# A change to a kernel

A Trainium2 kernel in raw Bass. Each change is traced through the code before it is run; then its result is given, and at the end why.

## The inputs

From the reference program:

~~~python
D_MODEL = 1024
BATCH = 1
SEQ = 512
DEPTH = 2
CHUNK = 64
N_MIXERS = 2
POOL_WINDOWS = (2, 4, 8, 16)
N_POOL_GROUPS = len(POOL_WINDOWS)
POOL_GROUP_DIM = D_MODEL // N_POOL_GROUPS
SGU_BLOCK = 128
SGU_GROUPS = 4
SGU_DIM = D_MODEL
SGU_GROUP_DIM = SGU_DIM // SGU_GROUPS
N_MEM = 256
MEM_HEADS = 4
MEM_HEAD_DIM = D_MODEL // MEM_HEADS
D_FF = 4 * D_MODEL
EPS = 1e-6
N_A_LAYERS = (DEPTH + 1) // 2
N_B_LAYERS = DEPTH // 2
kernel_name = "hybrid_pool_sgu_memory_trunk"
_drawn_inputs = setup_inputs
def setup_inputs(seed: int = 0) -> dict:
    key = jax.random.key(seed)
    ks = jax.random.split(key, 24)
    f32 = jnp.float32
    def nrm(k, shape, scale):
        return jax.random.normal(k, shape, f32) * scale
    def gain(k, shape):
        return 1.0 + 0.05 * jax.random.normal(k, shape, f32)
    out_scale = 0.5
    return {
        "x": jax.random.normal(ks[0], (BATCH, SEQ, D_MODEL), f32),
        "mem": jax.random.normal(ks[1], (BATCH, N_MEM, D_MODEL), f32),
        "norm_mix_g": gain(ks[2], (DEPTH, D_MODEL)),
        "norm_mem_g": gain(ks[3], (DEPTH, D_MODEL)),
        "norm_memkv_g": gain(ks[4], (DEPTH, D_MODEL)),
        "norm_ffn_g": gain(ks[5], (DEPTH, D_MODEL)),
        "final_norm_g": gain(ks[6], (D_MODEL,)),
        "pool_w": nrm(ks[7], (N_A_LAYERS, N_POOL_GROUPS, POOL_GROUP_DIM, POOL_GROUP_DIM), POOL_GROUP_DIM ** -0.5),
        "pool_scale": 0.5 + 0.05 * jax.random.normal(ks[8], (N_A_LAYERS, D_MODEL), f32),
        "sgu_w_in": nrm(ks[9], (N_B_LAYERS, D_MODEL, 2 * SGU_DIM), D_MODEL ** -0.5),
        "sgu_ln_g": gain(ks[10], (N_B_LAYERS, SGU_DIM)),
        "sgu_ln_b": nrm(ks[11], (N_B_LAYERS, SGU_DIM), 0.02),
        "sgu_w_s": nrm(ks[12], (N_B_LAYERS, SGU_GROUPS, SGU_BLOCK, SGU_BLOCK), 0.5 * SGU_BLOCK ** -0.5),
        "sgu_b_s": gain(ks[13], (N_B_LAYERS, SGU_GROUPS, SGU_BLOCK)),
        "sgu_w_out": nrm(ks[14], (N_B_LAYERS, SGU_DIM, D_MODEL), out_scale * SGU_DIM ** -0.5),
        "mem_w_q": nrm(ks[15], (DEPTH, D_MODEL, D_MODEL), D_MODEL ** -0.5),
        "mem_w_kv": nrm(ks[16], (DEPTH, D_MODEL, 2 * D_MODEL), D_MODEL ** -0.5),
        "mem_w_o": nrm(ks[17], (DEPTH, D_MODEL, D_MODEL), out_scale * D_MODEL ** -0.5),
        "ffn_w1": nrm(ks[18], (DEPTH, D_MODEL, D_FF), D_MODEL ** -0.5),
        "ffn_w2": nrm(ks[19], (DEPTH, D_FF, D_MODEL), out_scale * D_FF ** -0.5),
    }
def setup_inputs(seed=0):
    import zlib
    import numpy as np
    out = dict(_drawn_inputs(seed))
    spreads = {}
    factors = {'norm_mem_g': 8.0, 'norm_memkv_g': 8.0, 'sgu_ln_g': 8.0, 'sgu_ln_b': 8.0, 'sgu_b_s': 4.402}
    for name, (base, spread) in spreads.items():
        noise = np.random.default_rng([zlib.crc32(name.encode()), seed]).standard_normal(out[name].shape)
        drawn = base * np.exp(spread * noise) if base else spread * noise
        out[name] = __import__('jax').numpy.asarray(drawn.astype(out[name].dtype))
    for name, factor in factors.items():
        out[name] = (out[name] * factor).astype(out[name].dtype)
    return out
~~~

## The kernel

This version passes the check below. Parts that the changes do not touch are left out, as marked.

~~~python
import numpy as np
import concourse.bass as bass
from concourse import mybir
F32 = mybir.dt.float32
F32R = mybir.dt.float32r
ALU = mybir.AluOpType
ACT = mybir.ActivationFunctionType
AX_X = mybir.AxisListType.X
P = 128
D = 1024
S = 512
NMEM = 256
HEADS = 4
FF = 4096
GROUPS = 4
KT = D // P
ST = S // P
NT = NMEM // P
FB = FF // D
EPS = 1e-6
# ... lines 21 to 23 left out
RING = 4
AHEAD = RING - 1
# ... lines 26 to 30 left out
PARTS = (("k0", 8), ("v0", 4), ("pool", 2), ("v0b", 4), ("q0", 8), ("o0", 8), ("f0", 64),
# ... lines 32 to 34 left out
    at, base = 0, {}
# ... lines 36 to 39 left out
class Numbers:
    def __init__(self):
        self.bank = {}
# ... lines 43 to 46 left out
        self.ready = {}
        self.used = {}
        self.hi = {}
        self.lo = {}
        self.z = {}
        self.count = {"bank": 0, "ready": 0, "hi": 0, "lo": 0, "z": 0}
        self.chunk = chunk_bases()
        self.walk()
    def add(self, key, *kinds, at=None):
        maps = {"bank": self.bank, "ready": self.ready, "hi": self.hi, "lo": self.lo, "z": self.z}
        for kind in kinds:
            if kind == "bank":
                p = self.next if at is None else at
                if at is None:
                    self.next = (p + 1) % BANKS
                self.phys[key], self.prev[key] = p, self.user.get(p, -1) + 1
                self.user[p] = self.count["bank"]
            maps[kind][key] = self.count[kind]
            self.count[kind] += 1
    def tiles(self, name, n, *kinds):
# ... lines 67 to 81 left out
    def row_chunk(self, name, i, nt, *kinds):
        if i % 4 < 3:
            self.used[self.chunk[name] + i] = self.count["ready"]
            self.count["ready"] += 1
        else:
            for t in range(nt):
                self.add((name, i // 4 * nt + t), "bank", "ready", *kinds)
            self.used[self.chunk[name] + i] = self.count["ready"] - 1
    def walk(self):
# ... lines 91 to 105 left out
        for part in range(2):
# ... lines 107 to 123 left out
        self.tiles("sp", 8, "bank", "ready", "z", "hi", "lo")
# ... lines 125 to 128 left out
        for i in range(2):
            self.kv_chunk("v1", i, None)
        for j in range(4):
            self.add(("kT1", j), "bank", "ready", "hi", at=keys[j])
        for i in range(2, KT):
# ... lines 134 to 140 stand in the diff
        self.add(f"stat_mem_att{l}", "bank")
        for h in range(HEADS + 2):
            if h < HEADS:
                self.add((f"q{l}", 2 * h), "bank", "ready", "z", "hi", "lo")
            last = h == HEADS + 1
# ... lines 146 to 153 left out
                self.tiles(f"s{l}{h - 1}", 2, "bank", "ready")
# ... lines 155 to 160 left out
        for m in range(8):
            at = None if m < 2 else (first + 2 + m) % BANKS if m < 6 else None
            self.add((f"o{l}", m), "bank", "ready", at=at)
            self.used[self.chunk[f"o{l}"] + m] = self.ready[f"o{l}", m]
        self.tiles(f"xg_ffn{l}", KT, "hi", "lo")
        self.add(f"stat_ffn{l}", "bank")
# ... lines 167 to 178 stand in the diff
    place = [FIRST_SLOT]
    def at(offset, name, shape, dt=F32):
        return nc.alloc_sbuf_tensor_at(name, shape, dt, offset=offset)
    def region(nbytes):
        here = place[0]
        place[0] += nbytes + (-nbytes) % 64
        return here
    KB = 1024
    tile_bytes = KT * S * 4
# ... lines 188 to 194 stand in the diff
    v_raw = at(b_off, "v_raw", [P, ST, D])
    y_hi, y_lo = at(b_off, "y_hi", [P, ST, D], F32R), at(b_off + tile_bytes, "y_lo", [P, ST, D], F32R)
    mem_raw = at(b_off + tile_bytes, "mem_raw", [P, KT, NMEM])
    w_raw = at(region(RING * 4 * KB), "w_raw", [P, RING, 1024])
    w_hi = at(region(RING * 4 * KB), "w_hi", [P, RING, 1024], F32R)
# ... lines 200 to 210 left out
    p_off = region(16 * KB)
    probs = at(p_off, "probs", [P, ST, NMEM])
    pt_hi, pt_lo = at(p_off + 8 * KB, "pt_hi", [P, NT, S], F32R), at(p_off + 12 * KB, "pt_lo", [P, NT, S], F32R)
    ln_gain, ln_bias = at(p_off, "ln_gain", [P, D]), at(p_off + 4 * KB, "ln_bias", [P, D])
# ... lines 215 to 220 stand in the diff
    k_tok = at(p_off + 8 * KB, "k_tok", [P, NT, D])
    z_off = region(4 * KB)
    z = at(z_off, "z", [P, 2, S])
    warm = at(z_off, "warm", [P, S], F32R)
    sq = at(region(4 * KB), "sq", [P, 2, S])
    rstd = at(region(2 * KB), "rstd", [P, S])
    band_hi = at(region(GROUPS * 2 * BAND * 4), "band_hi", [P, GROUPS, 2, BAND], F32R)
    edge_lo = at(region(GROUPS * PAD * 4), "edge_lo", [P, GROUPS, PAD], F32R)
    ssq = at(region(2 * KB), "ssq", [P, S])
    x2 = at(region(2 * KB), "x2", [P, S])
    diag = at(region(2 * KB), "diag", [P, ST, P])
    ident = at(region(512), "ident", [P, P])
    ones = at(region(512), "ones", [P, P])
    gains = at(region(len(GAINS) * 8 * 4), "gains", [P, len(GAINS) * 8])
    eps = at(region(64), "eps", [P, 1])
    sd = at(region(64), "sd", [P, ST])
# ... lines 237 to 245 left out
    ssq_tok = at(region(64), "ssq_tok", [P, ST])
    row_sum = at(region(64), "row_sum", [P, ST])
    r_sum = at(region(64), "r_sum", [P, ST])
    bn = at(region(ST * 2 * 6 * 4), "bn", [P, ST, 2, 6])
# ... lines 250 to 255 stand in the diff
        return nc.alloc_semaphore(name)
    w_loaded = [sem(f"w_loaded{i}") for i in range(RING)]
    consts_loaded = [sem(f"consts_loaded{i}") for i in range(2)]
    mem_loaded = [sem(f"mem_loaded{i}") for i in range(len(MEM_PIECES) + 1)]
# ... lines 260 to 264 left out
    out_stored = sem("out_stored")
    whi_ready = sem("whi_ready")
    wlo_ready = sem("wlo_ready")
    psum_ready = sem("psum_ready")
    taken = sem("taken")
# ... lines 270 to 275 left out
    lo_ready = sem("lo_ready")
    sq_ready = sem("sq_ready")
    squares_ready = sem("squares_ready")
    ssq_step = sem("ssq_step")
    sums_ready = sem("sums_ready")
# ... lines 281 to 291 left out
    gelu_ready = sem("gelu_ready")
    ln_step = sem("ln_step")
    sdln_ready = sem("sdln_ready")
    norm_ready = sem("norm_ready")
# ... lines 296 to 302 stand in the diff
    def row_gain(c):
        for name, first, l in (("k0", 0, 0), ("v0", 0, 0), ("v0b", 4, 0), ("k1", 0, 1), ("v1", 0, 1)):
            n = dict(PARTS)[name]
            if C[name] <= c < C[name] + n:
                return gain(f"kv{l}", c - C[name] + first)
        return 1.0
    def bank(key):
        return ps[N.phys[key]][:, :]
    with nc.Block() as block:
        @block.sync
        def _(sp):
            def load(c, slot):
                sp.dma_start(w_raw[:, slot, :], weights[c]).then_inc(w_loaded[slot], 16)
            def mem_piece(i):
                k = slice(*MEM_PIECES[i])
                sp.dma_start(mem0_raw[:, k, :], mem_t[:, k, :]).then_inc(mem_loaded[i], 16)
            def x_half(half):
                k = slice(KT // 2 * half, KT // 2 * (half + 1))
                sp.dma_start(x[:, k, :], x_t[:, k, :]).then_inc(x_loaded[half], 16)
            def rows_half(half):
                t = slice(ST // 2 * half, ST // 2 * (half + 1))
                sp.dma_start(x_tok[:, t, :], x_rows[:, t, :]).then_inc(rows_loaded[half], 16)
            def next_load(c):
                sp.wait_ge(wlo_ready, c - RING + 1)
# ... lines 327 to 346 left out
            with sp.Fori(3, rounds) as i:
                for slot in range(RING):
                    sp.wait_ge(wlo_ready, RING * i + slot - RING + 1)
                    load(RING * i + slot, slot)
# ... lines 351 to 360 stand in the diff
                slot = c % RING
                if b is None:
                    if c >= CHUNKS:
                        return
                    if c >= RING:
                        act.wait_ge(psum_ready, N.used[c - RING] + 1)
                    act.wait_ge(w_loaded[slot], 16 * (c // RING + 1))
                else:
                    act.wait_ge(psum_ready, N.used[c - RING] + 1 + 16 * b)
                    act.wait_ge(w_loaded[slot], 16 * (c // RING + 1) + 64 * b)
                act.activation(w_hi[:, slot, :], w_raw[:, slot, :], ACT.Copy, scale=row_gain(c) if b is None else 1.0).then_inc(whi_ready, 1)
            def hi(dst, src, scale=1.0):
                act.activation(dst, src, ACT.Copy, scale=scale).then_inc(hi_ready, 1)
            def root(n, src, dst, nt, wait=True):
                if wait:
                    act.wait_ge(sums_ready, n if n else 1)
                act.activation(dst[:, 0:nt], src[:, 0:nt], ACT.Sqrt, bias=eps[:], scale=1.0 / D).then_inc(sd_ready, 1)
            def hi_residual_tile(xkey, g, m):
                act.wait_ge(taken, N.bank[xkey] + 1)
                hi(a_hi[:, m, :], x[:, m, :], gain(g, m))
            act.dma_start(gains[:], gains_d).then_inc(consts_loaded[0], 16)
# ... lines 382 to 385 left out
            def x_split(half):
                act.wait_ge(x_loaded[half], 16)
                for m in range(KT // 2 * half, KT // 2 * (half + 1)):
                    hi(a_hi[:, m, :], x[:, m, :], gain("mix0", m))
            def row_squares(t):
# ... lines 391 to 394 left out
                act.activation(squares[:].rearrange("p a s -> p (a s)"), x_tok[:, t, :], ACT.Square,
                               accum_out=ssq_tok[:, t:t + 1]).then_inc(rowstat_ready, 1)
# ... lines 397 to 451 left out
            def attention(l, stat):
# ... lines 453 to 462 left out
                for h in range(HEADS + 2):
# ... lines 464 to 471 left out
                    if 1 <= h <= HEADS:
                        for t in range(ST):
                            act.wait_ge(negmax_ready, 2 * (HEADS * l + h - 1) + t // 2 + 1)
                            act.activation(probs[:, t, :], bank((f"s{l}{h - 1}", t // 2))[:, t % 2 * NMEM:t % 2 * NMEM + NMEM],
                                           ACT.Exp, bias=neg_max[:, t:t + 1], scale=ATT_SCALE,
                                           accum_out=row_sum[:, t:t + 1]).then_inc(exp_ready, 1)
                    if h >= 2:
                        for j in range(2):
                            act.wait_ge(psum_ready, N.ready[f"pv{l}{h - 2}", j] + 1)
# ... lines 481 to 484 left out
            def mlp(l, stat):
                c = C[f"f{l}"]
                root(stat, bank(f"stat_ffn{l}"), sd, ST)
                with act.Fori(0, FB - 1) as b:
                    for m in range(8):
                        hi_weights(c + m + AHEAD, b)
                        act.wait_ge(sq_ready, 8 * FB * l + m + 1 + 8 * b)
# ... lines 492 to 495 left out
                for m in range(8):
                    hi_weights(c + m + AHEAD + 16 * b)
                    act.wait_ge(sq_ready, 8 * FB * l + m + 1 + 8 * b)
                    hi(b_hi[:, m, :], sq[:, m % 2, :])
                for m in range(8):
# ... lines 501 to 509 stand in the diff
            act.dma_start(ws_raw[:], ws_t).then_inc(sgu_loaded, 16)
            act.dma_start(bs[:], bs_d.partition_broadcast(P)).then_inc(sgu_loaded, 16)
            mlp(0, 3)
            act.dma_start(mem_raw[:], mem_t).then_inc(mem_loaded[3], 16)
            root(4, bank("stat_sgu"), sd, ST)
            for i in range(8):
                hi_weights(C["sv"] + i + AHEAD)
                if i % 4 == 3:
                    for t in range(ST):
                        r = i // 4 * 4 + t
                        act.wait_ge(psum_ready, N.ready["sv", r] + 1)
                        act.wait_ge(rtok_ready, 5)
                        act.activation(v_raw[:, t, i // 4 * 512:i // 4 * 512 + 512], bank(("sv", r)), ACT.Gelu_apprx_tanh,
                                       scale=r_tok[:, t:t + 1]).then_inc(gelu_ready, 1)
            act.wait_ge(ln_step, ST)
            act.activation(sd_ln[:], mv[:, :, 1], ACT.Sqrt, bias=eps[:]).then_inc(sdln_ready, 1)
            act.wait_ge(masked, 1)
            hi(ws_hi[:], ws_raw[:])
            for m in range(8):
                hi_weights(C["su"] + m + AHEAD)
                act.wait_ge(taken, N.bank["su", m] + 1)
# ... lines 531 to 535 left out
            act.wait_ge(psum_ready, N.ready["su", 7] + 1)
# ... lines 537 to 546 left out
            for i in range(KT):
                hi_weights(C["v1"] + i + RING)
                if i == 1:
                    for j in range(4):
                        act.wait_ge(psum_ready, N.ready["kT1", j] + 1)
                        hi(k_hi[:, 2 * j:2 * j + 2, :].rearrange("p k n -> p (k n)"), bank(("kT1", j)))
            for r in range(2 * NT):
                act.wait_ge(psum_ready, N.ready["v1", r] + 1)
                hi(v_hi[:, r // 2, r % 2 * 512:r % 2 * 512 + 512], bank(("v1", r)), r_mem[:, r // 2:r // 2 + 1])
            for m in range(8):
                if m:
# ... lines 558 to 565 stand in the diff
                if slot is None:
                    if c >= CHUNKS:
                        return
                    slot = c % RING
                dve.wait_ge(whi_ready, c + 1)
                g = row_gain(c) if isinstance(c, int) else 1.0
                if isinstance(g, float):
                    dve.tensor_tensor(w_lo[:, slot, :], w_raw[:, slot, :], w_hi[:, slot, :].bitcast(F32),
                                      ALU.subtract).then_inc(wlo_ready, 1)
                else:
                    dve.scalar_tensor_tensor(out=w_lo[:, slot, :], in0=w_raw[:, slot, :], scalar=g,
                                             in1=w_hi[:, slot, :].bitcast(F32), op0=ALU.mult,
                                             op1=ALU.subtract).then_inc(wlo_ready, 1)
            def lo(n, dst, src, hi_part):
# ... lines 580 to 585 left out
            def lo_residual(key, g, m):
                lo_scaled(N.hi[key, m], a_lo[:, m, :], x[:, m, :], gain(g, m), a_hi[:, m, :]).then_inc(lo_ready, 1)
            root_steps = [0]
            def reciprocal_root(out_ap, sd_ap, value, nt, ready):
                def step(ins):
                    root_steps[0] += 1
                    ins.then_inc(root_step, 1)
                    dve.wait_ge(root_step, root_steps[0])
                r0, t = root_0[:, 0:nt], root_t[:, 0:nt]
                step(dve.reciprocal(r0, sd_ap))
                step(dve.tensor_tensor(t, r0, r0, ALU.mult))
                step(dve.tensor_tensor(t, t, value, ALU.mult))
                step(dve.tensor_scalar(t, t, -0.5, 1.5, ALU.mult, ALU.add))
                dve.tensor_tensor(out_ap, r0, t, ALU.mult).then_inc(ready, 1)
# ... lines 600 to 606 left out
            def spread(n, key):
                token_root(n, bank(key), sd, r_tok, ST)
                for t in range(ST):
                    last = dve.tensor_scalar(diag[:, t, :], ident[:], r_tok[:, t:t + 1], None, ALU.mult)
                last.then_inc(diag_ready, 1)
                dve.wait_ge(bcast_ready, n - 1)
                dve.tensor_copy(rstd[:], bank(key)).then_inc(taken, 1)
                dve.wait_ge(taken, N.bank[key] + 1)
# ... lines 615 to 629 left out
            def values_lo(l):
                for r in range(2 * NT):
                    key = (f"v{l}", r)
                    cols = slice(r % 2 * 512, r % 2 * 512 + 512)
# ... lines 634 to 677 left out
            for n in range(8):
                cols = slice(n % 2 * 512, n % 2 * 512 + 512)
# ... lines 680 to 699 left out
            def attention(l, stat):
# ... lines 701 to 712 left out
                def softmax(h):
                    n = HEADS * l + h
                    for j in range(2):
# ... lines 716 to 720 left out
                        dve.tensor_scalar(neg_max[:, 2 * j:2 * j + 2], row_max[:, 2 * j:2 * j + 2], -ATT_SCALE, None,
                                          ALU.mult).then_inc(negmax_ready, 1)
# ... lines 723 to 725 left out
                    for t in range(ST):
                        ins = dve.tensor_scalar(probs[:, t, :], probs[:, t, :], r_sum[:, t:t + 1], None, ALU.mult)
                        if t % 2:
                            ins.then_inc(taken, 1)
                for h in range(HEADS + 2):
                    if h < HEADS:
                        q_tile(2 * h)
                    if h >= 2:
                        for j in range(NT):
                            key = (f"pT{l}{h - 2}", j)
                            lo(N.hi[key], pt_lo[:, j, :], bank(key), pt_hi[:, j, :]).then_inc(taken, 1)
# ... lines 737 to 740 left out
                    if h >= 2:
                        for j in range(2):
                            key = (f"pv{l}{h - 2}", j)
                            m = 2 * (h - 2) + j
                            lo(N.hi[key], b_lo[:, m, :], bank(key), b_hi[:, m, :]).then_inc(taken, 1)
                for m in range(8):
                    add_residual(f"o{l}", m)
                    lo_weights(C[f"o{l}"] + m + AHEAD)
                    dve.wait_ge(taken, N.bank[f"o{l}", m] + 1)
                    lo_residual(f"xg_ffn{l}", f"ffn{l}", m)
# ... lines 751 to 757 stand in the diff
                        dve.wait_ge(psum_ready, N.ready[key] + 1 + 16 * b)
                        dve.tensor_tensor(zt, bank(key), rstd[:], ALU.mult).then_inc(taken, 1)
                        dve.wait_ge(taken, N.bank[key] + 1 + 16 * b)
                        dve.scalar_tensor_tensor(out=sq[:, m % 2, :], in0=zt, scalar=0.0, in1=zt,
                                                 op0=ALU.max, op1=ALU.mult).then_inc(sq_ready, 1)
                        split(m)
# ... lines 764 to 769 stand in the diff
                        dve.tensor_tensor(x[:, m, :], bank(key), x[:, m, :], ALU.add).then_inc(taken, 1)
                        split(8 + m)
                        after(m)
                with dve.Fori(0, FB - 1) as b:
                    block_of(b, lambda m: None, lambda j: lo_weights(c + j + AHEAD + 16 * b, (c + j + AHEAD) % RING))
                b = FB - 1
                def next_input(m):
# ... lines 777 to 783 stand in the diff
            for i in range(8):
                lo_weights(C["sv"] + i + AHEAD)
                if i % 4 == 3:
                    for t in range(ST):
                        dve.wait_ge(gelu_ready, i // 4 * 4 + t + 1)
                        dve.bn_stats(bn[:, t, i // 4, :], v_raw[:, t, i // 4 * 512:i // 4 * 512 + 512])\
                           .then_inc(taken, 1)
            dve.wait_ge(taken, N.bank['sv', 7] + 1)
# ... lines 792 to 800 left out
            lo(N.hi["ws", 0], ws_lo[:], ws_raw[:], ws_hi[:]).then_inc(lo_ready, 1)
            for m in range(8):
# ... lines 803 to 806 left out
                if m < ST:
                    dve.tensor_scalar(v_raw[:, m, :], v_raw[:, m, :], mv[:, m, 0:1], r_ln[:, m:m + 1],
                                      ALU.subtract, ALU.mult).then_inc(norm_ready, 1)
# ... lines 810 to 812 left out
            for half in range(2):
                k = slice(KT // 2 * half, KT // 2 * (half + 1))
                lo(N.hi["m1", half], mem_lo[:, k, :], mem_raw[:, k, :], mem_hi[:, k, :]).then_inc(lo_ready, 1)
            dve.wait_ge(gelu_ready, 16)
            for m in range(8):
# ... lines 818 to 820 left out
                dve.wait_ge(psum_ready, N.ready[key] + 1)
                dve.tensor_tensor(z[:, N.z[key] % 2, :].rearrange("p (b n) -> p b n", b=ST),
                                  bank(key)[:].rearrange("p (b n) -> p b n", b=ST),
                                  bs[:, m // 2, None, :].broadcast_to([P, ST, P]),
                                  ALU.add).then_inc(taken, 1)
                if m >= 1:
                    lo(N.hi["sp", m - 1], b_lo[:, m - 1, :], sq[:, (m - 1) % 2, :], b_hi[:, m - 1, :]).then_inc(lo_ready, 1)
            lo_weights(C["k1"] + RING + 1)
            lo(N.hi["sp", 7], b_lo[:, 7, :], sq[:, 1, :], b_hi[:, 7, :]).then_inc(lo_ready, 1)
# ... lines 830 to 837 left out
            for m in range(8):
                add_residual("so", m)
                if m:
                    lo_weights(C["so"] + m + AHEAD)
                dve.wait_ge(taken, N.bank["so", m] + 1)
# ... lines 843 to 857 stand in the diff
                    dst = ssq if m == 0 else x2
                    pool.tensor_tensor(dst[:], x[:, m, :], x[:, m, :], ALU.mult).then_inc(ssq_step, 1)
                    steps[0] += 1
                    if m:
                        pool.wait_ge(ssq_step, steps[0])
                        pool.tensor_tensor(ssq[:], ssq[:], x2[:], ALU.add).then_inc(ssq_step, 1)
                        steps[0] += 1
# ... lines 865 to 867 left out
            for m in range(KT):
                pool.wait_ge(squares_ready, m + 1)
                if m % 4 == 0:
                    pool.wait_ge(lo_ready, N.lo["xg_mem0", m + 3] + 1)
                if m == 0:
                    pool.tensor_copy(ssq[:], x_sq[:, 0, :]).then_inc(ssq_step, 1)
                else:
                    pool.wait_ge(ssq_step, m)
                    pool.tensor_tensor(ssq[:], ssq[:], x_sq[:, m, :], ALU.add).then_inc(ssq_step, 1)
# ... lines 877 to 880 left out
            for t in range(ST):
                pool.wait_ge(norm_ready, t + 1)
                pool.tensor_tensor(v_raw[:, t, :], v_raw[:, t, :], ln_gain[:], ALU.mult).then_inc(affine_step, 1)
                pool.wait_ge(affine_step, 2 * t + 1)
                pool.tensor_tensor(v_raw[:, t, :], v_raw[:, t, :], ln_bias[:], ALU.add).then_inc(affine_step, 1)
            pool.wait_ge(gelu_ready, 16)
            for m in range(8):
                pool.wait_ge(taken, N.bank["sp", m] + 1)
                if m >= 2:
                    pool.wait_ge(lo_ready, N.lo["sp", m - 2] + 1)
# ... lines 891 to 897 stand in the diff
            def three(out_ap, s_hi, s_lo, m_hi, m_lo, start, stop):
                pe.matmul(out_ap, s_hi, m_lo, start=start, stop=False)
                pe.matmul(out_ap, s_hi, m_hi, start=False, stop=False)
                return pe.matmul(out_ap, s_lo, m_hi, start=False, stop=stop)
            def wait_bank(key, step=0):
                if N.prev[key]:
                    pe.wait_ge(taken, N.prev[key] + step)
            def wait_split(key, step=0):
                if key in N.lo:
                    pe.wait_ge(lo_ready, N.lo[key] + 1 + step)
                else:
                    pe.wait_ge(taken, N.bank[key] + 1)
# ... lines 910 to 912 left out
            def tile_of(c, key, m_hi, m_lo, need=None, i=0, cstep=0, rstep=0, need_step=0, width=S):
                pe.wait_ge(wlo_ready, c + 1 + cstep)
                wait_bank(key, rstep)
                h, l = ring(c)
                for k in range(KT):
                    if need is not None:
                        wait_split((need, k), need_step)
# ... lines 920 to 926 stand in the diff
                    h = w_hi[:, c % RING, :].rearrange("p (k n) -> p k n", k=2)
# ... lines 928 to 941 stand in the diff
                            last.then_inc(psum_ready, 1)
                    yield
            def sums(key, nt, norm=None, squares=None):
                wait_bank(key)
                if squares is None:
                    pe.wait_ge(ssq_step, KT + SSQ * norm)
                for t in range(nt):
                    added = ssq if squares is None else squares[:, 0, :]
                    last = pe.matmul(bank(key)[:, t:t + 1], added[:, t * P:(t + 1) * P], ones[:, 0:1], start=True, stop=True)
                last.then_inc(sums_ready, 1)
            def bcast(n, key, nt):
                pe.wait_ge(diag_ready, n - 1)
                pe.matmul(bank(key)[:, 0:nt * P], ones[:], diag[:, 0:nt, :], start=True, stop=True).then_inc(bcast_ready, 1)
# ... lines 955 to 958 left out
            def kv_chunk(c, name, k, m_hi, m_lo):
                pe.wait_ge(wlo_ready, c + 1)
                for r in range(2 * NT):
# ... lines 962 to 964 left out
                    tok, cols = slice(r // 2 * P, r // 2 * P + P), slice(r % 2 * 512, r % 2 * 512 + 512)
                    last = three(bank(key), m_hi[:, k, tok], m_lo[:, k, tok], w_hi[:, c % RING, cols], w_lo[:, c % RING, cols],
                                 k == 0, k == KT - 1)
                    if k == KT - 1 or r == 2 * NT - 1:
                        last.then_inc(psum_ready, 1)
            def keys_transposed(l):
                pe.wait_ge(taken, N.bank[f"k{l}", 2 * NT - 1] + 1)
                for j in range(4):
                    key = (f"kT{l}", j)
                    wait_bank(key)
                    for m in (2 * j, 2 * j + 1):
                        for t in range(NT):
                            at_col = m % 2 * NMEM + t * P
                            last = pe.transpose(bank(key)[:, at_col:at_col + P], k_tok[:, t, m * P:(m + 1) * P], ident[:])
# ... lines 979 to 992 left out
            for n in range(8):
# ... lines 994 to 997 left out
                tok = slice(t * P, (t + 1) * P)
                for g in range(2):
                    for k in range(2):
# ... lines 1001 to 1004 left out
                        last = three(bank(key)[:, g * 256:g * 256 + 256], a_hi[:, dim, tok], a_lo[:, dim, tok],
# ... lines 1006 to 1010 left out
            for part in range(2):
                kv_chunk(C["v0b"] + part, "v0", 4 + part, mem0_hi, mem0_lo)
                for t in range(ST):
                    for m in range(4 * part, 4 * part + 4):
# ... lines 1015 to 1026 left out
                        last = pe.matmul(to, y_hi[:, t, dims], band_hi[:, g, min(t, 1), 0:n], start=False, stop=(t == ST - 1),
# ... lines 1028 to 1035 left out
            def attention(l, stat, norm):
# ... lines 1037 to 1043 left out
                def scores(h):
                    wait_split((f"q{l}", 2 * h + 1))
                    for t in range(ST):
# ... lines 1047 to 1049 left out
                        tok = slice(t * P, (t + 1) * P)
                        for j in range(2):
                            b = (2 * h + j) % 4
                            last = three(bank(key)[:, t % 2 * NMEM:t % 2 * NMEM + NMEM], q_hi[:, b, tok], q_lo[:, b, tok],
# ... lines 1054 to 1056 left out
                def transposes(h):
                    for j in range(NT):
                        key = (f"pT{l}{h}", j)
                        wait_bank(key)
                        for t in range(ST):
                            if t % 2 == 0:
                                pe.wait_ge(taken, N.bank[f"s{l}{h}", t // 2] + 1)
                            last = pe.transpose(bank(key)[:, t * P:(t + 1) * P], probs[:, t, j * P:(j + 1) * P], ident[:])
                        last.then_inc(psum_ready, 1)
                def values(h):
                    for j in range(2):
                        key = (f"pv{l}{h}", j)
                        wait_bank(key)
                        cols = slice((2 * h + j) * P, (2 * h + j + 1) * P)
                        for n in range(NT):
                            wait_split((f"pT{l}{h}", n))
                            last = three(bank(key)[:], v_hi[:, n, cols], v_lo[:, n, cols], pt_hi[:, n, :], pt_lo[:, n, :],
                                         n == 0, n == NT - 1)
                        last.then_inc(psum_ready, 1)
                def out_part(m, first, end):
# ... lines 1077 to 1081 left out
                    for k in range(first, end):
                        wait_split((f"pv{l}{k // 2}", k % 2))
                        last = three(bank((f"o{l}", m))[:], h[:, k, :], lw[:, k, :], b_hi[:, k, :], b_lo[:, k, :],
# ... lines 1085 to 1108 left out
            def mlp(l, stat, norm):
# ... lines 1110 to 1113 left out
                def down(m, b):
                    tile_of(c + 8 + m, (f"fo{l}0", m), b_hi, b_lo, need=f"fh{l}0" if m == 0 else None,
                            cstep=16 * b, rstep=16 * b, need_step=8 * b)
# ... lines 1117 to 1120 left out
                with pe.Fori(0, FB - 1) as b:
                    for m in range(2, 8):
                        up(m, b)
                    for m in range(8):
                        down(m, b)
                    for m in range(2):
# ... lines 1127 to 1134 stand in the diff
            for half in range(2):
                for _ in rows_of("sv", C["sv"], half, a_hi, a_lo, ST, 4 * half, need="xg_sgu" if half == 0 else None):
                    if n == 0:
                        sums("stat_sgu", ST, norm=2)
                    if n == 1:
# ... lines 1140 to 1144 left out
            for m in range(8):
                wait_bank(("sp", m))
                cols = slice(m * P, (m + 1) * P)
                for b in range(ST):
                    if m == 0:
                        wait_split(("v_norm", b))
                    last = three(bank(("sp", m))[:, b * P:(b + 1) * P], g_hi[:, b, cols], g_lo[:, b, cols],
                                 ws_hi[:, m // 2, :], ws_lo[:, m // 2, :], True, True)
                last.then_inc(psum_ready, 1)
# ... lines 1154 to 1157 left out
            for k in range(KT):
                kv_chunk(C["v1"] + k, "v1", k, mem_hi, mem_lo)
                if k == 1:
                    keys_transposed(1)
            for m in range(8):
# ... lines 1163 to 1177 stand in the diff
def row_pairs(w):
    return w.reshape(4, 2, P, 2, 512).transpose(3, 0, 2, 1, 4).reshape(8, P, 1024)
def band_table():
    i, o = np.arange(P)[:, None], np.arange(BAND)[None, :]
    inside = (o >= i)
    table = np.zeros((P, GROUPS, BAND + PAD), np.float32)
    for g, w in enumerate(WINDOWS):
        near = inside & (o - i < w)
        table[:, g, :BAND] = near / np.float32(w) - (o == i)
        count = np.minimum(o + 1, w).astype(np.float32)
        table[:, g, BAND:] = (near / count - (o == i))[:, :PAD]
    return table
def kernel(x, mem, norm_mix_g, norm_mem_g, norm_memkv_g, norm_ffn_g, final_norm_g,
           pool_w, pool_scale, sgu_w_in, sgu_ln_g, sgu_ln_b, sgu_w_s, sgu_b_s, sgu_w_out,
           mem_w_q, mem_w_kv, mem_w_o, ffn_w1, ffn_w2):
    import concourse.bacc as bacc
    from concourse.bass_utils import run_bass_kernel_spmd as run
    def channels(a):
        return np.ascontiguousarray(np.asarray(a)[0].T.reshape(KT, P, -1).transpose(1, 0, 2))
# ... lines 1197 to 1203 stand in the diff
    parts["v0b"], parts["v0"] = parts["v0"][4:], parts["v0"][:4]
    parts["pool"] = np.asarray(pool_w)[0].reshape(2, 2, 2, P, 256).transpose(0, 3, 1, 2, 4).reshape(2, P, 1024)
    w_in = np.asarray(sgu_w_in)[0]
    parts["su"], parts["sv"] = columns(w_in[:, :D]), row_pairs(w_in[:, D:])
    parts["so"] = columns(np.asarray(sgu_w_out)[0])
    weights = np.concatenate([parts[name] for name, _ in PARTS])
    gains = {"mix0": norm_mix_g[0], "mix1": norm_mix_g[1], "mem0": norm_mem_g[0], "mem1": norm_mem_g[1],
             "kv0": norm_memkv_g[0], "kv1": norm_memkv_g[1], "ffn0": norm_ffn_g[0], "ffn1": norm_ffn_g[1],
             "final": final_norm_g, "pool_scale": pool_scale[0]}
    gains = np.concatenate([np.asarray(gains[g]).reshape(KT, P) for g in GAINS])
    arrays = {
        "x_t": channels(x), "x_rows": np.ascontiguousarray(np.asarray(x)[0].reshape(ST, P, D).transpose(1, 0, 2)), "mem_t": channels(mem), "weights": weights, "gains": np.ascontiguousarray(gains.T),
# ... lines 1216 to 1227 stand in the diff
~~~

## The check

Each version is built for the chip and then run in the instruction-level simulator with its race detector on. The run must end, and the outputs must be finite and agree with the reference within bounds. A version can fail by a data race, a semaphore race, a deadlock, NaN or inf, wrong values, a read of memory that it has not written, or a refusal by the build. The simulator fills memory that was never written with NaN and refuses most reads of bytes that still belong to an earlier tile.

## Change 1, to the kernel above

~~~diff
--- before.py
+++ after.py
@@ -134,7 +134,6 @@
             self.kv_chunk("v1", i, values, "hi")
         self.projection("so")
         self.attention_and_mlp(1)
-        self.add("stat_final", "bank")
     def attention_and_mlp(self, l):
         if l:
             self.tiles(f"xg_mem{l}", KT, "hi", "lo")
@@ -167,12 +166,19 @@
         for b in range(FB):
             c = self.chunk[f"f{l}"] + 16 * b
             self.tiles(f"fh{l}{b}", 8, "bank", "ready", "z", "hi", "lo")
+            for m in range(8):
+                self.used[c + m] = self.ready[f"fh{l}{b}", m]
+            if (l, b) == (1, FB - 1):
+                self.chunk["final"] = c + 8
+                for i in range(8):
+                    self.row_chunk("final", i, ST)
+                continue
             self.tiles(f"fo{l}{b}", 8, "bank", "ready")
             for m in range(8):
-                self.used[c + m], self.used[c + 8 + m] = self.ready[f"fh{l}{b}", m], self.ready[f"fo{l}{b}", m]
+                self.used[c + 8 + m] = self.ready[f"fo{l}{b}", m]
         if l == 0:
             self.tiles("xg_sgu", KT, "hi", "lo")
-def trunk_kernel(nc, x_t, x_rows, mem_t, weights, gains_d, ws_t, bs_d, lng_d, lnb_d, ident_d, band_d, out):
+def trunk_kernel(nc, x_t, x_rows, mem_t, weights, gains_d, ws_t, bs_d, lng_d, lnb_d, ident_d, band_d, last_gain_d, out):
     C = chunk_bases()
     N = Numbers()
     FIRST_SLOT = nc.sbuf_base + (-nc.sbuf_base) % 64
@@ -188,7 +194,7 @@
     x = at(region(tile_bytes), "x", [P, KT, S])
     a_off = region(2 * tile_bytes)
     a_hi, a_lo = at(a_off, "a_hi", [P, KT, S], F32R), at(a_off + tile_bytes, "a_lo", [P, KT, S], F32R)
-    out_tiles = at(a_off, "out_tiles", [P, KT, S])
+    out_rows = at(a_off, "out_rows", [P, ST, D])
     mem_hi, mem_lo = at(a_off, "mem_hi", [P, KT, NMEM], F32R), at(a_off + tile_bytes, "mem_lo", [P, KT, NMEM], F32R)
     b_off = region(2 * tile_bytes)
     b_hi, b_lo = at(b_off, "b_hi", [P, KT, S], F32R), at(b_off + tile_bytes, "b_lo", [P, KT, S], F32R)
@@ -215,6 +221,7 @@
     ws_raw = at(p_off + 8 * KB, "ws_raw", [P, GROUPS, P])
     ws_hi, ws_lo = at(p_off + 10 * KB, "ws_hi", [P, GROUPS, P], F32R), at(p_off + 12 * KB, "ws_lo", [P, GROUPS, P], F32R)
     bs = at(p_off + 14 * KB, "bs", [P, GROUPS, P])
+    last_gain = at(p_off, "last_gain", [P, D])
     x_sq = at(p_off, "x_sq", [P, KT, S])
     mem0_raw = at(p_off, "mem0_raw", [P, KT, NMEM])
     mem_sq = at(p_off + 8 * KB, "mem_sq", [P, KT, NMEM])
@@ -250,6 +257,11 @@
     mv = at(region(64), "mv", [P, ST, 2])
     sd_ln = at(region(64), "sd_ln", [P, ST])
     r_ln = at(region(64), "r_ln", [P, ST])
+    half_ssq = at(region(64), "half_ssq", [P, 2, ST])
+    last_bias = at(region(64), "last_bias", [P, ST])
+    last_ms = at(region(64), "last_ms", [P, ST])
+    last_sd = at(region(64), "last_sd", [P, ST])
+    last_r = at(region(64), "last_r", [P, ST])
     assert place[0] <= nc.sbuf_usable_end, (place[0], nc.sbuf_usable_end)
     ps = [nc.alloc_psum_tensor(f"ps{i}", [P, S], F32) for i in range(BANKS)]
     def sem(name):
@@ -296,7 +308,13 @@
     affine_step = sem("affine_step")
     gated_ready = sem("gated_ready")
     masked = sem("masked")
-    out_ready = sem("out_ready")
+    out_ready = [sem(f"out_ready{i}") for i in range(2)]
+    gain_loaded = sem("gain_loaded")
+    lastsq_ready = sem("lastsq_ready")
+    scaled_ready = sem("scaled_ready")
+    lastbias_ready = sem("lastbias_ready")
+    lastsd_ready = sem("lastsd_ready")
+    lastr_ready = sem("lastr_ready")
     def gain(name, m):
         i = GAINS.index(name) * 8 + m
         return gains[:, i:i + 1]
@@ -351,10 +369,12 @@
             for c in range(rounds * RING, CHUNKS):
                 sp.wait_ge(wlo_ready, c - RING + 1)
                 load(c, c % RING)
-            for m in range(KT):
-                sp.wait_ge(out_ready, m + 1)
-                sp.dma_start(out[m], out_tiles[:, m, :]).then_inc(out_stored, 16)
-            sp.wait_ge(out_stored, 16 * KT)
+            for t in range(ST):
+                for half in (1, 0):
+                    cols = slice(512 * half, 512 * half + 512)
+                    sp.wait_ge(out_ready[half], t + 1)
+                    sp.dma_start(out[t, :, cols], out_rows[:, t, cols]).then_inc(out_stored, 16)
+            sp.wait_ge(out_stored, 16 * 2 * ST)
         @block.scalar
         def _(act):
             def hi_weights(c, b=None):
@@ -501,9 +521,35 @@
                     hi_weights(c + 8 + m + AHEAD + 16 * b)
                     if l == 0:
                         hi_residual_tile((f"fo{l}{b}", m), "mix1", m)
-                if l == 1:
-                    act.wait_ge(taken, N.bank[f"fo{l}{b}", KT - 1] + 1)
-                    act.activation(sq[:, 0, :], x[:, KT - 1, :], ACT.Square).then_inc(squares_ready, 1)
+            def last_rows():
+                def last_square(half, t):
+                    key = ("final", 4 * half + t)
+                    act.wait_ge(psum_ready, N.ready[key] + 1)
+                    act.activation(sq[:, t % 2, :], bank(key), ACT.Square,
+                                   accum_out=half_ssq[:, half, t:t + 1]).then_inc(lastsq_ready, 1)
+                def last_root(t):
+                    act.wait_ge(lastsq_ready, ST + t + 1)
+                    act.wait_ge(lastbias_ready, 1)
+                    act.activation(last_sd[:, t:t + 1], half_ssq[:, 1, t:t + 1], ACT.Sqrt, bias=last_bias[:, t:t + 1],
+                                   scale=1.0 / D).then_inc(lastsd_ready, 1)
+                def first_half_out(t):
+                    act.wait_ge(lastr_ready, t + 1)
+                    act.wait_ge(scaled_ready, t + 1)
+                    act.activation(out_rows[:, t, 0:512], out_rows[:, t, 0:512], ACT.Copy,
+                                   scale=last_r[:, t:t + 1]).then_inc(out_ready[0], 1)
+                act.wait_ge(sq_ready, 2 * 8 * FB)
+                act.wait_ge(lo_ready, N.lo[f"fh1{FB - 1}", 7] + 1)
+                for t in range(ST):
+                    if t >= 2:
+                        act.wait_ge(lastsq_ready, t - 1)
+                    last_square(0, t)
+                for t in range(ST):
+                    act.wait_ge(lastsq_ready, ST + t - 1)
+                    last_square(1, t)
+                    last_root(t)
+                    if t:
+                        first_half_out(t - 1)
+                first_half_out(ST - 1)
             attention(0, 2)
             act.dma_start(ln_gain[:], lng_d.partition_broadcast(P)).then_inc(sgu_loaded, 16)
             act.dma_start(ln_bias[:], lnb_d.partition_broadcast(P)).then_inc(sgu_loaded, 16)
@@ -558,8 +604,9 @@
                     hi_weights(C["so"] + m + AHEAD)
                 hi_residual_tile(("so", m), "mem1", m)
             attention(1, 5)
+            act.dma_start(last_gain[:], last_gain_d.partition_broadcast(P)).then_inc(gain_loaded, 16)
             mlp(1, 6)
-            root(7, bank("stat_final"), sd, ST)
+            last_rows()
         @block.vector
         def _(dve):
             def lo_weights(c, slot=None):
@@ -751,7 +798,7 @@
             def mlp(l, stat):
                 c = C[f"f{l}"]
                 spread(stat, f"stat_ffn{l}")
-                def block_of(b, after, split):
+                def block_of(b, after, split, down=True):
                     for m in range(8):
                         key = (f"fh{l}0", m)
                         zt = z[:, N.z[key] % 2, :]
@@ -764,6 +811,9 @@
                         dve.wait_ge(sq_ready, 8 * FB * l + m + 1 + 8 * b)
                         lo(N.hi[key] + 8 * b, b_lo[:, m, :], sq[:, m % 2, :], b_hi[:, m, :]).then_inc(lo_ready, 1)
                     for m in range(8):
+                        if not down:
+                            split(8 + m)
+                            continue
                         key = (f"fo{l}0", m)
                         dve.wait_ge(psum_ready, N.ready[key] + 1 + 16 * b)
                         dve.wait_ge(taken, N.bank[key] - 15 + 16 * b)
@@ -777,7 +827,31 @@
                     dve.wait_ge(taken, N.bank[f"fo{l}{FB - 1}", m] + 1)
                     if l == 0:
                         lo_residual("xg_sgu", "mix1", m)
-                block_of(b, next_input, lambda j: lo_weights(c + j + AHEAD + 16 * b))
+                block_of(b, next_input, lambda j: lo_weights(c + j + AHEAD + 16 * b), down=l == 0)
+            def last_rows():
+                dve.wait_ge(gain_loaded, 16)
+                def scaled(half, t):
+                    key = ("final", 4 * half + t)
+                    cols = slice(512 * half, 512 * half + 512)
+                    dve.wait_ge(psum_ready, N.ready[key] + 1)
+                    dve.tensor_tensor(out_rows[:, t, cols], bank(key), last_gain[:, cols], ALU.mult).then_inc(scaled_ready, 1)
+                for t in range(ST):
+                    scaled(0, t)
+                dve.wait_ge(lastsq_ready, ST)
+                dve.tensor_scalar(last_bias[:], half_ssq[:, 0, :], 1.0 / D, EPS, ALU.mult, ALU.add).then_inc(lastbias_ready, 1)
+                dve.wait_ge(lastbias_ready, 1)
+                for t in range(ST):
+                    scaled(1, t)
+                    one = slice(t, t + 1)
+                    cols = slice(512, 1024)
+                    dve.wait_ge(lastsq_ready, ST + t + 1)
+                    dve.tensor_scalar(last_ms[:, one], half_ssq[:, 1, one], 1.0 / D, last_bias[:, one], ALU.mult, ALU.add)
+                    dve.wait_ge(lastsd_ready, t + 1)
+                    reciprocal_root(last_r[:, one], last_sd[:, one], last_ms[:, one], 1, lastr_ready)
+                    dve.wait_ge(lastr_ready, t + 1)
+                    dve.wait_ge(scaled_ready, ST + t + 1)
+                    dve.tensor_scalar(out_rows[:, t, cols], out_rows[:, t, cols], last_r[:, one], None,
+                                      ALU.mult).then_inc(out_ready[1], 1)
             attention(0, 2)
             mlp(0, 3)
             spread(4, "stat_sgu")
@@ -843,15 +917,12 @@
                 lo_residual("xg_mem1", "mem1", m)
             attention(1, 5)
             mlp(1, 6)
-            spread(7, "stat_final")
-            for m in range(KT):
-                dve.scalar_tensor_tensor(out=out_tiles[:, m, :], in0=x[:, m, :], scalar=gain("final", m), in1=rstd[:],
-                                         op0=ALU.mult, op1=ALU.mult).then_inc(out_ready, 1)
+            last_rows()
         @block.gpsimd
         def _(pool):
             steps = [0]
-            def sum_squares(key, tiles=KT):
-                for m in range(tiles):
+            def sum_squares(key):
+                for m in range(KT):
                     pool.wait_ge(taken, N.bank[key, m] + 1)
                     if steps[0]:
                         pool.wait_ge(ssq_step, steps[0])
@@ -891,7 +962,6 @@
                 pool.tensor_tensor(sq[:, m % 2, :], z[:, N.z["sp", m] % 2, :], u[:, m, :], ALU.mult).then_inc(gated_ready, 1)
             sum_squares("so")
             sum_squares("o1")
-            sum_squares(f"fo1{FB - 1}", KT - 1)
         @block.tensor
         def _(pe):
             SSQ = 2 * KT - 1
@@ -920,7 +990,7 @@
                     last = three(bank(key)[:, 0:width], h[:, k, :], l[:, k, :], m_hi[:, k, :], m_lo[:, k, :],
                                  k == 0, k == KT - 1)
                 last.then_inc(psum_ready, 1)
-            def rows_of(name, c0, half, s_hi, s_lo, nt, first_result, need=None):
+            def rows_of(name, c0, half, s_hi, s_lo, nt, first_result, need=None, seeded=False):
                 for quarter in range(4):
                     c = c0 + 4 * half + quarter
                     pe.wait_ge(wlo_ready, c + 1)
@@ -928,14 +998,14 @@
                     l = w_lo[:, c % RING, :].rearrange("p (k n) -> p k n", k=2)
                     for t in range(nt):
                         key = (name, first_result + t)
-                        if quarter == 0:
+                        if quarter == 0 and not seeded:
                             wait_bank(key)
                         for j in range(2):
                             k = 2 * quarter + j
                             if need is not None and t == 0:
                                 wait_split((need, k))
                             tok = slice(t * P, (t + 1) * P)
-                            pe.matmul(bank(key)[:], s_hi[:, k, tok], l[:, j, :], start=(k == 0), stop=False)
+                            pe.matmul(bank(key)[:], s_hi[:, k, tok], l[:, j, :], start=(k == 0 and not seeded), stop=False)
                             pe.matmul(bank(key)[:], s_hi[:, k, tok], h[:, j, :], start=False, stop=False)
                             last = pe.matmul(bank(key)[:], s_lo[:, k, tok], h[:, j, :], start=False, stop=(k == KT - 1))
                         if quarter == 3 or t == nt - 1:
@@ -1127,8 +1197,16 @@
                         up(m, b + 1)
                 for m in range(2, 8):
                     up(m, FB - 1)
-                for m in range(8):
-                    down(m, FB - 1)
+                if l == 0:
+                    for m in range(8):
+                        down(m, FB - 1)
+            def residual_rows(half):
+                for t in range(ST):
+                    key = ("final", 4 * half + t)
+                    wait_bank(key)
+                    for j in range(4):
+                        pe.matmul(bank(key)[:, j * P:(j + 1) * P], x[:, 4 * half + j, t * P:(t + 1) * P], ident[:],
+                                  start=(j == 0), stop=False, is_transpose=True)
             attention(0, 2, 0)
             mlp(0, 3, 1)
             n = 0
@@ -1163,15 +1241,12 @@
                 tile_of(C["so"] + m, ("so", m), b_hi, b_lo, need="sp" if m == 0 else None)
             attention(1, 5, 3)
             mlp(1, 6, 4)
-            wait_bank("stat_final")
-            pe.wait_ge(ssq_step, KT + SSQ * 5 - 2)
-            pe.wait_ge(squares_ready, KT + 1)
-            for t in range(ST):
-                for i, part in enumerate((ssq, sq[:, 0, :])):
-                    last = pe.matmul(bank("stat_final")[:, t:t + 1], part[:, t * P:(t + 1) * P], ones[:, 0:1],
-                                     start=(i == 0), stop=(i == 1))
-            last.then_inc(sums_ready, 1)
-            bcast(7, "stat_final", ST)
+            pe.wait_ge(taken, N.bank[f"fo1{FB - 2}", KT - 1] + 1)
+            for half in range(2):
+                residual_rows(half)
+                for _ in rows_of("final", C["f1"] + 16 * (FB - 1) + 8, half, b_hi, b_lo, ST, 4 * half,
+                                 need=f"fh1{FB - 1}" if half == 0 else None, seeded=True):
+                    pass
 def columns(w):
     n = w.shape[1] // P
     return w.reshape(KT, P, n, P).transpose(2, 1, 0, 3).reshape(n, P, KT * P)
@@ -1197,7 +1272,8 @@
     def layer(l):
         w1, w2 = np.asarray(ffn_w1)[l], np.asarray(ffn_w2)[l]
         kv = np.asarray(mem_w_kv)[l]
-        ffn = [c for b in range(FB) for c in (columns(w1[:, b * D:(b + 1) * D]), columns(w2[b * D:(b + 1) * D]))]
+        ffn = [c for b in range(FB) for c in (columns(w1[:, b * D:(b + 1) * D]),
+                                              (row_pairs if (l, b) == (1, FB - 1) else columns)(w2[b * D:(b + 1) * D]))]
         return {f"k{l}": kv[:, :D].reshape(KT, P, D), f"v{l}": kv[:, D:].reshape(KT, P, D), f"q{l}": columns(np.asarray(mem_w_q)[l]),
                 f"o{l}": columns(np.asarray(mem_w_o)[l]), f"f{l}": np.concatenate(ffn)}
     parts = {**layer(0), **layer(1)}
@@ -1216,12 +1292,11 @@
         "ws_t": np.ascontiguousarray(np.asarray(sgu_w_s)[0].transpose(2, 0, 1)),
         "bs": np.ascontiguousarray(np.asarray(sgu_b_s)[0]),
         "ln_g": np.ascontiguousarray(np.asarray(sgu_ln_g)[0]), "ln_b": np.ascontiguousarray(np.asarray(sgu_ln_b)[0]),
-        "ident": np.eye(P, dtype=np.float32), "band": band_table(),
+        "ident": np.eye(P, dtype=np.float32), "band": band_table(), "last_gain": np.ascontiguousarray(np.asarray(final_norm_g)),
     }
     nc = bacc.Bacc("TRN2", target_bir_lowering=False, num_devices=1, dynamic_dma_scratch_size=8192)
     aps = [nc.dram_tensor(f"in_{name}", a.shape, F32, kind="ExternalInput").ap() for name, a in arrays.items()]
-    out = nc.dram_tensor("out_t", (KT, P, S), F32, kind="ExternalOutput").ap()
+    out = nc.dram_tensor("out_rows", (ST, P, D), F32, kind="ExternalOutput").ap()
     trunk_kernel(nc, *aps, out)
     r = run(nc, [{f"in_{name}": a for name, a in arrays.items()}], core_ids=[0])
-    out_t = r.results[0]["out_t"]
-    return np.ascontiguousarray(out_t.reshape(D, S).T).reshape(1, S, D)
+    return np.ascontiguousarray(r.results[0]["out_rows"]).reshape(1, S, D)
~~~

### Trace

1. Hunks in order.
- Numbers: "stat_final" is dropped. For (l,b)=(1,3), "fo13" is replaced by `row_chunk("final", i, ST)`, i=0..7.
- Signature: `last_gain_d` is added.
- Buffers: `out_rows` at a_off (4×1024×4 = 16 KB), `last_gain` at p_off (4 KB), five 64-byte regions.
- Semaphores: `out_ready` becomes two, plus six new.
- SP: eight output DMAs of [128,512].
- ACT: the old tail is removed; `last_rows` and a gain DMA are added.
- DVE: `down` flag and `last_rows`; the final spread is removed.
- Pool: the last sum is removed.
- PE: `seeded`, `residual_rows`; the last `down` is removed.
- Host: `row_pairs` for the last w2 block, a new input, a row-major output.

2. Do the new numbers match the PE increments? `row_chunk` gives chunks 0,1,2 one ready each, and chunk 3 gives keys 0..3, then the same for 4..7 with keys 4..7. `rows_of` increments on `quarter == 3 or t == nt - 1`: 1,1,1,4 per half. That is 14 in all and agrees. `used[c + m]` for fh is now set before the branch, so used[] stays complete.

3. Weight layout. `row_pairs` orders chunks as (column half, row quarter), each [P, 2, 512]. Row index = 256·quarter + 128·j + p, and `k = 2 * quarter + j` with b_hi tile k matches. Eight chunks replace eight chunks, so offsets stand.

4. Banks. The eight fh13 keys take eight consecutive banks, and final 0..7 rotate onto the same eight. `wait_bank(("final", t))` waits for taken ≥ bank(fh13,t)+1, which DVE raises when it reads that fh bank. Nothing reuses the final banks, so no `taken` is needed on them.

5. Is x finished when PE transposes it? `pe.wait_ge(taken, N.bank[f"fo1{FB - 2}", KT - 1] + 1)` covers the eighth residual add of block 2; DVE raises `taken` in bank order, and with `down=False` nothing writes x again. That line closes it.

6. Does the seed survive? j=0 has start=True and clears the bank's written-bits; j=1,2,3 write columns 128..511 with start False onto clear bits, overwrite, and set them. The Trainium skill's PSUM page says an fp32 transpose sets its bits. `start=(k == 0 and not seeded)` is False, so the products add. Tile 4·half+j lands at columns 128j, tokens on partitions: the right elements. x and ident are both F32 and the output is F32. Any grouping check is not shown.

7. Weight ring at the tail. DVE's `split(8 + m)` for m=0..4 prepares final chunks 3..7; later ones return at CHUNKS. Final 4 needs whi, and ACT waits for used[final 0], reached once PE finishes quarter 0, which needs only fh splits and chunk 0. Final 7 waits for used[final 3], the end of half 0, whose PE work needs nothing from DVE's `last_rows`. Half 1 uses other banks. No cycle.

8. `out_rows` over a_hi. The first write, `scaled(0,0)`, waits for psum_ready of final 0. The skill's tensor-engine page says matmuls complete in program order, so all fh13 reads of a_hi are over.

9. `last_gain` over probs. The DMA follows ACT's waits for `pv1 3` results; those matmuls follow the PE transposes that read probs. The ACT sequencer has passed those waits before issuing. Its reader waits `gain_loaded` 16.

10. sq as scratch. ACT waits sq_ready 2·8·4 = 64 and lo_ready for fh13,7, so DVE's writes and reads of sq are done. WAW between squares: t=2 waits 1, t=3 waits 2; half 1 t=0 waits 3, t=1 waits 4, t=2 waits 5, t=3 waits 6. Each covers the square two before in the same slot.

11. Statistics. lastsq counts 1..4 for half 0, 5..8 for half 1. DVE waits 4 and writes last_bias = ssq0/D + EPS. ACT root t waits lastsq 5+t and lastbias 1: sqrt(ssq1/D + last_bias), the full mean square. DVE's last_ms for t waits 5+t and carries no increment, but it is read only after `step` waits on later DVE completions, and the skill's engine page calls DVE strict FIFO. The reciprocal therefore has written inputs. The `accum_out` form matches row_sum, and each half_ssq column is written once.

12. Output order. ACT `first_half_out(0)` stands after square and root of t=1 and waits lastr 1, scaled 1. DVE t=0 needs lastsq 5 and lastsd 1, both earlier on ACT; last trip, lastr 4 needs lastsd 4, also earlier than `first_half_out(3)`. DVE's own in-place scaling waits scaled_ready 4+t+1. `out_ready[0]` has only ACT, `out_ready[1]` only DVE. SP waits t+1 on each, then 128 = 16·8. No mixed increments.

13. Do two engines meet in one final bank? `last_square(1, t)` on ACT and `scaled(1, t)` on DVE wait on the same psum_ready value and both read bank("final", 4+t); nothing orders them. The skill's PSUM page says a ScalarE read with a VectorE read of one bank and quadrant collides on hardware, reads included. Other visible pairs, such as hi then lo, are ordered by data. As memory accesses these are two reads of finished data, so neither value can differ by order. Whether the detector counts read with read as a bank conflict is not shown; this stays open as a risk.

14. Leftovers. `next_input` still names "fo13" but is not called when l=1. The `stat_final` matmuls, `bcast` and `spread` for 7 vanish together with their producers, and pool's removed sum has no reader left. Input order ends ident, band, last_gain, matching the signature. out[t,:,cols] is [128,512] on both sides. Growth is 320 bytes; the total cannot be formed from the printed lines.

15. Weighing. Numbering, aliasing, seeding and waits all close. The riskiest new access is the unordered pair of reads in step 13; as a write-free pair it is not a data race in the ordinary sense, and its operands are closed by `wait_ge(psum_ready, N.ready[key] + 1)` on both engines. The second risk is the seeded transpose group, closed by the start at j=0. A pass is expected, with a bank conflict as the main alternative.

Verdict before the run: it passes the check (chance of passing: 68 in 100).

### Result

The version failed with a data race.

~~~text
PsumBankConflict: PSUM bank conflict (core 0): DVE READ(ps5) and the earlier Activation READ(ps5) both use PSUM bank 5, partitions 0-31, and nothing orders them: the earlier instruction is Activation instruction #501 and engine DVE is only synchronized with Activation instructions through #500.
Prior Instruction I-1317 : ACT Activation wait:S[psum_ready]>=310 out=[dt.float32@sq_93_set:[[1024, 128], [1, 512]], dt.float32@half_ssq_121_set:[[8, 128], [1, 1]]] in=[dt.float32@ps5_set:[[512, 128], [1, 512]], 0, 1, 0] func=ActivationFunctionType.Square  update:S[lastsq_ready]++1
Current Instruction I-3023 : DVE TensorTensor wait:S[psum_ready]>=310 out=[dt.float32@out_rows_52_set:[[4096, 128], [1, 512]]] in=[dt.float32@ps5_set:[[512, 128], [1, 512]], dt.float32@last_gain_86_set:[[1024, 128], [1, 512]]] op=AluOpType.mult  update:S[scaled_ready]++1
~~~

## Why change 1 failed

Another version passed the same check. Against the failing version:

~~~diff
--- before.py
+++ after.py
@@ -830,18 +830,17 @@
                 block_of(b, next_input, lambda j: lo_weights(c + j + AHEAD + 16 * b), down=l == 0)
             def last_rows():
                 dve.wait_ge(gain_loaded, 16)
-                def scaled(half, t):
-                    key = ("final", 4 * half + t)
-                    cols = slice(512 * half, 512 * half + 512)
-                    dve.wait_ge(psum_ready, N.ready[key] + 1)
+                def scaled(t):
+                    key = ("final", t)
+                    cols = slice(0, 512)
+                    dve.wait_ge(lastsq_ready, t + 1)
                     dve.tensor_tensor(out_rows[:, t, cols], bank(key), last_gain[:, cols], ALU.mult).then_inc(scaled_ready, 1)
                 for t in range(ST):
-                    scaled(0, t)
+                    scaled(t)
                 dve.wait_ge(lastsq_ready, ST)
                 dve.tensor_scalar(last_bias[:], half_ssq[:, 0, :], 1.0 / D, EPS, ALU.mult, ALU.add).then_inc(lastbias_ready, 1)
                 dve.wait_ge(lastbias_ready, 1)
                 for t in range(ST):
-                    scaled(1, t)
                     one = slice(t, t + 1)
                     cols = slice(512, 1024)
                     dve.wait_ge(lastsq_ready, ST + t + 1)
@@ -849,9 +848,8 @@
                     dve.wait_ge(lastsd_ready, t + 1)
                     reciprocal_root(last_r[:, one], last_sd[:, one], last_ms[:, one], 1, lastr_ready)
                     dve.wait_ge(lastr_ready, t + 1)
-                    dve.wait_ge(scaled_ready, ST + t + 1)
-                    dve.tensor_scalar(out_rows[:, t, cols], out_rows[:, t, cols], last_r[:, one], None,
-                                      ALU.mult).then_inc(out_ready[1], 1)
+                    dve.scalar_tensor_tensor(out=out_rows[:, t, cols], in0=bank(("final", ST + t)), scalar=last_r[:, one],
+                                             in1=last_gain[:, cols], op0=ALU.mult, op1=ALU.mult).then_inc(out_ready[1], 1)
             attention(0, 2)
             mlp(0, 3)
             spread(4, "stat_sgu")
~~~

Two engines read one finished PSUM bank with nothing between them. ACT squares it: `act.wait_ge(psum_ready, N.ready[key] + 1)`, then `act.activation(sq[:, t % 2, :], bank(key), ACT.Square, ...)`. DVE multiplies it by the gain in `scaled`, behind its own `dve.wait_ge(psum_ready, N.ready[key] + 1)`. I-1317 and I-3023, both on ps5, wait for the same PE count, psum_ready 310 in the message. DVE has waited on ACT only through #500, while the square is #501. The pair is likely ("final", 0), the first met; the message does not name t. `scaled(1, t)` against `last_square(1, t)` had the same defect.

The rule is in the message and in the skill's PSUM page: any two engines on one bank and quadrant must be ordered, two reads included.

The repair's `dve.wait_ge(lastsq_ready, t + 1)` puts the first-half product after the square. For the second half, the `scalar_tensor_tensor` reads the bank after the existing `dve.wait_ge(lastsq_ready, ST + t + 1)`. That is real ordering, a cure.

A chip would be exposed too: the page measured ScalarE-read with VectorE-read raising PSUM_COLLISION, with mostly wrong data in colliding readers. This kernel on a chip: not run.

The trace in hindsight. Step 13 went wrong. It found `last_square(1, t)` and `scaled(1, t)` on one bank, wrote "nothing orders them", cited the page's "reads included", and then left it open because "Whether the detector counts read with read as a bank conflict is not shown". The cited rule already makes read with read a conflict, and the result reports it as a data race. Step 13 also named only the second half; `scaled(0, t)` and `last_square(0, t)` share ("final", t) in the same way and come first. Before `scaled(1, t)`, DVE's latest `lastsq_ready` wait is for ST + t, which does not cover the half 1 square of t.

Step 15 is false where it says "waits all close" and takes `psum_ready` on both engines as enough for the pair: that shared wait orders each read after PE and lets the two start together. The passing version has neither pair unordered.

To carry over. When a change lets ScalarE and VectorE both read one PSUM result, look for a wait by one engine on the other's semaphore; a shared wait on the producer does not order the two reads, and reads alone conflict.
